# A change to a kernel

A Trainium2 kernel in Tile for eight cores. Each change is traced through the code before it is run; then its result is given, and at the end why.

## The inputs

From the reference program:

~~~python
D_MODEL = 1024
BATCH = 1
SEQ = 1024
DEPTH = 1
RET_HEADS = 4
RET_DK = 128
RET_DV = 256
RET_CHUNK = 128
GLA_HEADS = 4
GLA_DK = 128
GLA_DV = 256
GLA_RANK = 16
GLA_TAU = 16.0
GLA_LOG_GATE_MIN = -1.0
GLA_CHUNK = 64
SWA_Q_HEADS = 16
SWA_KV_HEADS = 4
SWA_HEAD_DIM = 64
SWA_WINDOW = 128
N_BRANCH = 3
BRANCH_WIDTH = RET_HEADS * RET_DV
D_FF = -(-8 * D_MODEL // (3 * 256)) * 256
NORM_EPS = 1e-6
GN_EPS = 1e-5
IN_SPLITS = (
    RET_HEADS * RET_DK, RET_HEADS * RET_DK, RET_HEADS * RET_DV, RET_HEADS * RET_DV,
    GLA_HEADS * GLA_DK, GLA_HEADS * GLA_DK, GLA_HEADS * GLA_DV, GLA_HEADS * GLA_DV, GLA_RANK,
    SWA_Q_HEADS * SWA_HEAD_DIM, SWA_KV_HEADS * SWA_HEAD_DIM, SWA_KV_HEADS * SWA_HEAD_DIM,
    N_BRANCH * D_MODEL,
)
D_IN = sum(IN_SPLITS)
kernel_name = "hybrid_retnet_gla_swa_gated_block"
_drawn_inputs = setup_float32
def setup_float32(seed: int = 0) -> dict:
    key = jax.random.key(0)
    ks = jax.random.split(key, 17)
    f32 = jnp.float32
    def nrm(k, shape, scale):
        return jax.random.normal(k, shape, f32) * scale
    def gain(k, n):
        return 1.0 + nrm(k, (DEPTH, n), 0.05)
    return {
        'x': nrm(ks[0], (BATCH, SEQ, D_MODEL), 1.0),
        'norm_mix_pre': gain(ks[1], D_MODEL),
        'norm_mix_post': gain(ks[2], D_MODEL),
        'w_in': nrm(ks[3], (DEPTH, D_MODEL, D_IN), D_MODEL ** -0.5),
        'ret_norm_w': gain(ks[4], RET_HEADS * RET_DV),
        'ret_norm_b': nrm(ks[5], (DEPTH, RET_HEADS * RET_DV), 0.02),
        'gla_w_alpha2': nrm(ks[6], (DEPTH, GLA_RANK, GLA_HEADS * GLA_DK), GLA_RANK ** -0.5),
        'gla_b_alpha': nrm(ks[7], (DEPTH, GLA_HEADS * GLA_DK), 0.1),
        'gla_norm_w': gain(ks[8], GLA_HEADS * GLA_DV),
        'attn_sinks': nrm(ks[9], (DEPTH, SWA_Q_HEADS), 0.5),
        'w_branch': nrm(ks[10], (DEPTH, N_BRANCH, BRANCH_WIDTH, D_MODEL), BRANCH_WIDTH ** -0.5),
        'w_out': nrm(ks[11], (DEPTH, D_MODEL, D_MODEL), D_MODEL ** -0.5),
        'norm_ffn_pre': gain(ks[12], D_MODEL),
        'norm_ffn_post': gain(ks[13], D_MODEL),
        'ffn_w_gate': nrm(ks[14], (DEPTH, D_MODEL, D_FF), D_MODEL ** -0.5),
        'ffn_w_up': nrm(ks[15], (DEPTH, D_MODEL, D_FF), D_MODEL ** -0.5),
        'ffn_w_down': nrm(ks[16], (DEPTH, D_FF, D_MODEL), D_FF ** -0.5),
    }
def setup_float32(seed=0):
    import zlib
    import numpy as np
    out = dict(_drawn_inputs(seed))
    spreads = {}
    factors = {'ret_norm_b': 4.897, 'attn_sinks': 3.247}
    for name, (base, spread) in spreads.items():
        noise = np.random.default_rng([zlib.crc32(name.encode()), seed]).standard_normal(out[name].shape)
        drawn = base * np.exp(spread * noise) if base else spread * noise
        out[name] = __import__('jax').numpy.asarray(drawn.astype(out[name].dtype))
    for name, factor in factors.items():
        out[name] = (out[name] * factor).astype(out[name].dtype)
    return out
def setup_inputs():
    return {k: jnp.asarray(v).astype(jnp.bfloat16) for k, v in setup_float32(0).items()}
~~~

## The kernel

This version passes the check below. Parts that the changes do not touch are left out, as marked.

~~~python
import math
import concourse.bass as bass
from concourse import mybir
from concourse.replica_groups import get_cc_xor_peer_info
F32 = mybir.dt.float32
BF16 = mybir.dt.bfloat16
I32 = mybir.dt.int32
U8 = mybir.dt.int8
ACT = mybir.ActivationFunctionType
ALU = mybir.AluOpType
AX = mybir.AxisListType
S = 1024
D = 1024
NT = 8
KD = 8
DFF = 2816
NF = DFF // 128
NEG = -1.0e30
GROUP = [list(range(8))]
C_GQ, C_GA, C_SQ, C_SK, C_GATE = 3072, 6144, 6160, 7184, 7696
KB = 1024
Z1 = 87 * KB
Z2 = 127 * KB
ZT = 177 * KB
TOP = 208 * KB - 160
OFF = {}
def _lay(start, items):
    for name, kb in items:
        OFF[name] = int(start)
        start += kb * KB
    return int(start)
_e = _lay(0, [("wbr0", 16), ("wbr2", 16), ("wbr1", 16), ("wout", 16), ("rcvg", 6), ("rcvs", 2),
              ("rcvl", 4), ("fin0", 1), ("fin1", 1), ("xoT", 2), ("wpost_e", 1), ("wpre2_e", 1), ("wpre2T", 0.03125), ("wpostT", 0.03125),
              ("scratch", 0.03125), ("wpost2", 1), ("fold", 0.5), ("ident", 0.25), ("ones", 0.25), ("mhalf", 0.03125),
              ("eps4", 0.03125), ("eps1", 0.03125), ("rq", 0.5), ("rb", 0.25)])
assert _e <= Z1
_lay(OFF["wout"], [("xo0", 1), ("xo1", 1), ("diag", 0.25)] + [(f"ho{i}", 0.5) for i in range(4)])
_lay(OFF["wbr1"], [("zm", 4), ("bcum", 4), ("junka", 2), ("junkv", 2)])
_e = _lay(Z1, [(f"hT{i}", 4) for i in range(4)] + [("wqk", 4), ("wvg", 8), ("wsq", 2), ("wskv", 2), ("wga", 0.5), ("wgt", 6), ("setup", 0.5)])
assert _e <= Z2
_e = _lay(Z2, [("vt", 4), ("ga_t", 4), ("gb_t", 4), ("sdec", 4), ("edec", 4), ("einv", 4),
               ("L", 8), ("P", 8), ("smask", 2), ("bias", 2), ("AT", 2), ("cmask", 0.5),
               ("sqT", 2), ("sv", 1), ("ob", 2), ("y", 2), ("qdT", 2), ("kiT", 2), ("skT", 2),
               ("msgg", 6), ("msgs", 2), ("lnw", 1.5), ("w_tmp", 1), ("dist", 1), ("dist_i", 1),
               ("ones_u", 1.5), ("w_eff", 1), ("b_eff", 0.5), ("th", 1), ("gs", 2)])
SMALL0, SMALL1 = _e, TOP
assert _e < TOP, _e
_lay(OFF["edec"], [("msgl", 4)])
_lay(OFF["AT"], [("wpre", 0.25)])
_lay(OFF["einv"], [("svT", 2)])
_lay(OFF["lnw"], [("st", 2)])
_lay(OFF["st"] + 2 * KB, [("PT", 4)])
assert OFF["PT"] + 4 * KB <= OFF["w_eff"]
_lay(OFF["smask"], [("kit", 2)])
_lay(OFF["y"], [("gaT", 2), ("alpha2", 0.25), ("ga_own", 0.25)])
_e = _lay(Z1, [(f"w{a}{i}", 8 if i < 5 else 4) for i in range(6) for a in "gu"])
assert _e <= ZT
_lay(OFF["wg0"], [("every0", 7), ("every1", 3.5), ("every2", 3.5)])
_lay(0, [(f"wd{i}", 8) for i in range(6)])
_e = _lay(ZT, [("mT", 2), ("ms", 4), ("mm2", 4), ("yw", 4), ("x1T", 2), ("x1f", 2), ("h2T", 2),
               ("hid", 5.5), ("sg", 2), ("n3", 0.0625)])
assert _e <= TOP, _e
_lay(OFF["yw"], [("ywT", 2), ("x1wT", 2)])
def input_shard_spec():
    head = ("core_b", "hbm")
    return {
        "x": (None, ("core_a", "core_b", "hbm"), None),
        "ret_norm_w": (None, head),
        "ret_norm_b": (None, head),
        "gla_norm_w": (None, head),
        "gla_w_alpha2": (None, None, head),
        "gla_b_alpha": (None, head),
        "attn_sinks": (None, ("core_a", "core_b", "hbm")),
    }
def kernel(tc, ins, outs):
    nc = tc.nc
    out = outs[0]
    pid_sp = nc.sync.partition_id()
    pid_dve = nc.vector.partition_id()
    x = ins["x"][0]
    w_in = ins["w_in"][0].rearrange("(k p) c -> p k c", p=128)
    with (
        tc.sbuf_pool(name="keep", bufs=1) as keep,
        tc.psum_pool(name="ps", bufs=1) as psp,
    ):
        small = [SMALL0]
        seen = {}
        def kt(shape, dt, name, bufs=1):
            free = math.prod(shape[1:]) * mybir.dt.size(dt)
            off = OFF.get(name, seen.get(name))
            if off is None:
                off = seen[name] = small[0]
                small[0] += -(-free // 32) * 32 * bufs
                assert small[0] <= SMALL1, (name, small[0])
            return keep.tile(shape, dt, name=name, tag=name, bufs=bufs, offset=off)
        def bank(shape, dt=F32, name="mm", tag="mm", bufs=8):
            return psp.tile(shape, dt, name=name, tag=tag, bufs=bufs)
        wbr = [None, None, None]
        ident = kt([128, 128], BF16, "ident")
        mhalf = kt([128, 8], F32, "mhalf")
        ones = kt([128, 128], BF16, "ones")
        eps4 = kt([128, 1], F32, "eps4")
        eps1 = kt([128, 1], F32, "eps1")
        msgg = kt([128, 8, 3, 128], BF16, "msgg")
        msgs = kt([128, 8, 128], BF16, "msgs")
        rcvg = kt([128, 24, 128], BF16, "rcvg")
        rcvs = kt([128, 8, 128], BF16, "rcvs")
        rcvl = kt([128, 8, 2, 128], BF16, "rcvl")
        xoT = kt([128, KD, 128], BF16, "xoT")
        wpostT = kt([128, KD], BF16, "wpostT")
        wpre2T = kt([128, KD], BF16, "wpre2T")
        wpost2 = kt([128, 512], BF16, "wpost2")
        fold = kt([128, 128], F32, "fold")
        hT = [kt([128, NT, 2, 128], BF16, f"hT{i}") for i in range(4)]
        def h_tile(k, t):
            return hT[k // 2][:, t, k % 2, :]
        def h_half(k, half):
            return hT[k // 2][:, half * 4 : half * 4 + 4, k % 2, :]
        gaT = kt([32, NT, 128], BF16, "gaT")
        ET = mybir.EngineType
        with (
            tc.manual_schedule(engines={ET.PE, ET.Activation, ET.DVE, ET.Pool, ET.SP}),
            tc.collective(
                replica_groups=GROUP,
                shared_outs=[rcvg[:], rcvs[:], rcvl[:], gaT[:]] + [piece[:] for piece in hT],
                sems=8,
            ) as cc,
        ):
            xo = [kt([128, 512], BF16, f"xo{h}") for h in range(2)]
            for h in range(2):
                nc.scalar.dma_start(out=xo[h][:], in_=x[:, h * 512 : (h + 1) * 512])
            wpre = kt([KD, 128], BF16, "wpre")
            nc.sync.dma_start(
                out=wpre[:], in_=ins["norm_mix_pre"][0].rearrange("(k p) -> k p", p=128)
            )
            wskv = kt([128, KD, 128], BF16, "wskv")
            wga = kt([128, KD, 32], BF16, "wga")
            nc.gpsimd.memset(wga[:], 0.0)
            kv_off = (pid_sp // 2) * 64
            for c in range(2):
                nc.sync.dma_start(
                    out=wskv[:, :, c * 64 : c * 64 + 64],
                    in_=w_in[:, :, bass.ds(C_SK + 256 * c + kv_off, 64)],
                )
            nc.sync.dma_start(out=wga[:, :, 0:16], in_=w_in[:, :, C_GA : C_GA + 16])
            wsq = kt([128, KD, 128], BF16, "wsq")
            nc.sync.dma_start(out=wsq[:], in_=w_in[:, :, bass.ds(C_SQ + pid_sp * 128, 128)])
            alpha2 = kt([32, 128], BF16, "alpha2")
            nc.gpsimd.memset(alpha2[:], 0.0)
            nc.sync.dma_start(out=alpha2[0:16, :], in_=ins["gla_w_alpha2"][0])
            balpha = kt([128, 1], BF16, "balpha")
            nc.sync.dma_start(out=balpha[:], in_=ins["gla_b_alpha"].rearrange("o p -> p o"))
            sink = kt([128, 2], BF16, "sink")
            nc.sync.dma_start(out=sink[:], in_=ins["attn_sinks"][0:1, :].to_broadcast([128, 2]))
            def after(ins, sent):
                tc.add_manual_dep(
                    ins.ins, sent.name,
                    mybir.DependencyInfo(
                        mybir.DependencyClass.Sync, mybir.DependencyReason.DATA
                    ),
                    reason="bulk loads behind the messages",
                )
            ones_f = kt([128, 128], BF16, "setup")
            nc.gpsimd.memset(ones_f[:], 1.0)
            nc.gpsimd.memset(mhalf[:], -0.5)
            nc.gpsimd.affine_select(
                out=ident[:], in_=ones_f[:], pattern=[[-1, 128]],
                compare_op=ALU.is_equal, fill=0.0, base=0, channel_multiplier=1,
            )
            scratch = kt([128, 1], F32, "scratch")
            nc.scalar.activation(scratch[:], ident[:, 0:1], ACT.Sqrt)
            smask = kt([128, NT, 128], BF16, "smask")
            nc.vector.memset(smask[:], 1.0)
            nc.vector.memset(smask[:, :, 0:1], 0.0)
            sv = kt([128, NT, 64], BF16, "sv")
            tab = kt([128, 7, 8], F32, "tab")
            nc.gpsimd.memset(tab[:], 0.0)
            nc.gpsimd.memset(tab[:, 0, 0:4], 1.0)
            nc.gpsimd.memset(tab[:, 1, 4:8], 1.0)
            nc.gpsimd.memset(tab[:, 3, 0:4], 1e-5)
            nc.gpsimd.memset(tab[:, 6, 0:4], 1e30)
            nc.gpsimd.memset(tab[:, 3, 4:8], 1e-6)
            rx = kt([128, 8], F32, "ssx")
            jk = kt([128, 512], BF16, "junka")
            nc.scalar.activation(jk[:], xo[0][:], ACT.Square, accum_out=rx[:, 0:1])
            jk = kt([128, 512], BF16, "junkv")
            nc.vector.scalar_tensor_tensor(
                out=jk[:], in0=xo[1][:], scalar=1.0, in1=xo[1][:], op0=ALU.mult, op1=ALU.mult,
                accum_out=rx[:, 1:2],
            )
            nc.gpsimd.tensor_scalar(rx[:, 2:3], rx[:, 0:1], 1.0 / D, 1e-6, ALU.mult, ALU.add)
            nc.scalar.activation(
                rx[:, 3:4], rx[:, 1:2], ACT.Sqrt, scale=1.0 / D, bias=rx[:, 2:3]
            )
            warm = bank([128, 512])
            for _ in range(4):
                nc.tensor.matmul(warm[:], lhsT=ident[:], rhs=smask[:, 0:4, :], start=True, stop=True)
            wpre_f = kt([128, KD], F32, "wpre_f")
            wps = bank([128, KD], BF16)
            nc.tensor.transpose(wps[:], wpre[:], ident[0:KD, 0:KD])
            diag = kt([128, 128], BF16, "diag")
            nc.vector.reciprocal(rx[:, 4:5], rx[:, 3:4])
            nc.vector.tensor_scalar_mul(diag[:], ident[:], rx[:, 4:5])
            nc.scalar.copy(wpre_f[:], wps[:])
            incx, hos = [], []
            for i in range(4):
                ho = kt([128, 2, 128], BF16, f"ho{i}")
                for j in range(2):
                    k = 2 * i + j
                    c = k % 4 * 128
                    tp = bank([128, 128])
                    nc.tensor.matmul(
                        tp[:], lhsT=xo[k // 4][:, c : c + 128], rhs=diag[:], start=True, stop=True
                    )
                    if j == 0:
                        nc.vector.tensor_scalar_mul(ho[:, j, :], tp[:], wpre_f[:, k : k + 1])
                    else:
                        nc.scalar.activation(
                            ho[:, j, :], tp[:], ACT.Copy, scale=wpre_f[:, k : k + 1]
                        )
                hos.append(ho)
            def send_h(i):
                incx.append(
                    cc.remote_dma_broadcast_einops(
                        hT[i][:], hos[i][:], remote_sem=cc.sems[3 + i],
                        repeat="R p k t -> S p R k t",
                    )
                )
            send_h(0)
            send_h(1)
            gps = bank([32, 128])
            for k in range(KD):
                nc.tensor.matmul(
                    gps[:], lhsT=wga[:, k, :], rhs=hos[k // 2][:, k % 2, :],
                    start=(k == 0), stop=(k == KD - 1),
                )
            ga_own = kt([32, 128], BF16, "ga_own")
            nc.vector.tensor_copy(ga_own[:], gps[:])
            inca = cc.remote_dma_broadcast_einops(
                gaT[:], ga_own[:], remote_sem=cc.sems[7], repeat="R p t -> S p R t"
            )
            send_h(2)
            sent = nc.cur_bb.bb.instructions[-1]
            send_h(3)
            cc.wait_inc(cc.sems[7], inca, acquire=[gaT[:]])
            for i in range(4):
                cc.wait_inc(cc.sems[3 + i], incx[i], acquire=[hT[i][:]])
            base_v = (pid_sp // 4) * 3072 + 1024 + (pid_sp % 4) * 256
            wvg = kt([128, KD, 2, 256], BF16, "wvg")
            for a in range(2):
                ld = nc.sync.dma_start(
                    out=wvg[:, :, a, :], in_=w_in[:, :, bass.ds(base_v + 1024 * a, 256)]
                )
                if a == 0:
                    after(ld, sent)
            lnw = kt([128, 3, 256], BF16, "lnw")
            for i, nm in enumerate(("ret_norm_w", "ret_norm_b", "gla_norm_w")):
                nc.sync.dma_start(out=lnw[:, i, :], in_=ins[nm][0:1, :].to_broadcast([128, 256]))
            base_sp = (pid_sp // 4) * 3072 + (pid_sp % 4) * 128
            wqk = kt([128, KD, 2, 128], BF16, "wqk")
            for a in (1, 0):
                nc.sync.dma_start(
                    out=wqk[:, :, a, :], in_=w_in[:, :, bass.ds(base_sp + 512 * a, 128)]
                )
            wgt = kt([128, KD, 3, 128], BF16, "wgt")
            nc.sync.dma_start(
                out=wgt[:].rearrange("p k n c -> p k (n c)"),
                in_=w_in[:, :, bass.ds(C_GATE + pid_sp * 384, 384)],
            )
            def proj(lhs_of_k, half, m=128):
                ps = bank([m, 512])
                for k in range(KD):
                    nc.tensor.matmul(
                        ps[:].rearrange("p (a c) -> p a c", a=4), lhsT=lhs_of_k(k),
                        rhs=h_half(k, half), start=(k == 0), stop=(k == KD - 1),
                    )
                return slice(half * 512, (half + 1) * 512), ps
            for h in range(2):
                tp = bank([128, 4, 128], BF16)
                for j in range(4):
                    nc.tensor.transpose(tp[:, j, :], xo[h][:, j * 128 : (j + 1) * 128], ident[:])
                nc.scalar.copy(xoT[:, h * 4 : h * 4 + 4, :], tp[:])
            for _ in range(1):
# ... lines 284 to 286 left out
            for c in range(2):
                fc = fold[:, c * 64 : c * 64 + 64]
                nc.gpsimd.tensor_add(fc, ident[:, 0:64], ident[:, 64:128])
                nc.gpsimd.tensor_scalar_mul(fc, fc, 1.0 / D)
            nc.gpsimd.memset(eps4[:], 4e-6)
            nc.gpsimd.memset(eps1[:], 1e-6)
            for h in range(4):
                nc.gpsimd.memset(tab[:, 2, h : h + 1], math.log1p(-(2.0 ** (-5 - h))))
# ... lines 295 to 313 left out
            nc.gpsimd.tensor_copy(dist[:], dist_i[:])
            bias = kt([128, 2, 256], F32, "bias")
            for a in range(2):
                nc.gpsimd.tensor_scalar_mul(bias[:, a, :], dist[:], cst[:, 4 + a : 5 + a])
            nc.gpsimd.affine_select(
                out=bias[:], in_=bias[:], pattern=[[0, 2], [-1, 256]],
                compare_op=ALU.is_ge, fill=NEG, base=128, channel_multiplier=1,
            )
            nc.gpsimd.affine_select(
                out=bias[:], in_=bias[:], pattern=[[0, 2], [1, 256]],
                compare_op=ALU.is_ge, fill=NEG, base=-1, channel_multiplier=-1,
            )
# ... lines 326 to 339 left out
            AT = kt([128, NT, 128], BF16, "AT")
# ... lines 341 to 346 left out
            def log_decay():
                for half in range(2):
                    ps = bank([128, 512])
                    sl = slice(half * 512, (half + 1) * 512)
                    nc.tensor.matmul(
                        ps[:], lhsT=alpha2[:],
                        rhs=gaT[:, half * 4 : half * 4 + 4, :].rearrange("p a c -> p (a c)"),
                        start=True, stop=True,
                    )
                    nc.vector.tensor_scalar(zm[:, sl], ps[:], zoff[:], -16.0, ALU.add, ALU.max)
                nc.scalar.activation(zm[:], zm[:], ACT.Exp, scale=-1.0)
                nc.scalar.activation(zm[:], zm[:], ACT.Ln, bias=1.0)
            for i in range(4):
                ks = (2 * i, 2 * i + 1)
                for pss, w in ((kps, wskv), (qps, wsq)):
                    for half in range(2):
                        for k in ks:
# ... lines 364 to 366 left out
                            )
                    if i == 3 and w is wskv:
                        for half in range(2):
                            sl = slice(half * 512, (half + 1) * 512)
# ... lines 371 to 378 left out
            def load_branch(n):
                wbr[n] = kt([128, KD, D], BF16, f"wbr{n}")
                nc.sync.dma_start(
                    out=wbr[n][:], in_=ins["w_branch"][0, n].rearrange("(k p) d -> p k d", p=128)
                )
# ... lines 384 to 394 left out
            def vg_proj(t):
                ps = bank([128, 2, 256])
                for k in range(KD):
                    nc.tensor.matmul(
                        ps[:].rearrange("p a c -> p (a c)"),
                        lhsT=h_tile(k, t),
                        rhs=wvg[:, k, :, :].rearrange("p a c -> p (a c)"),
                        start=(k == 0), stop=(k == KD - 1),
                    )
                return ps
            def vg_out(t, ps):
                nc.scalar.copy(vt[:, t, :], ps[:, 0, :])
                th = kt([128, 256], BF16, "th", bufs=2)
                nc.scalar.activation(th[:], ps[:, 1, :], ACT.Tanh, scale=0.5)
                gs = kt([128, 256], BF16, "gs", bufs=4)
                nc.vector.scalar_tensor_tensor(
                    out=gs[:], in0=th[:], scalar=1.0, in1=ps[:, 1, :],
                    op0=ALU.add, op1=ALU.mult,
                )
                nc.gpsimd.tensor_mul(ga_t[:, t, :], gs[:], w_eff[:])
                nc.gpsimd.tensor_mul(gb_t[:, t, :], gs[:], b_eff[:])
            class Window:
                def __init__(self, g):
                    self.g = g
                def scores(self):
                    g = self.g
                    self.L = kt([128, 8, 256], F32, "L")
                    self.P = kt([128, 8, 256], BF16, "P", bufs=2)
                    self.mx, self.nm, self.sm, self.es = (
                        kt([128, 8], F32, f"sw_{v}", bufs=2) for v in ("mx", "nm", "sm", "es")
                    )
                    for j2 in range(2):
                        pair = [bank([128, 2, 256]) for _ in range(2)]
                        k0s = [0 if g * 4 + j2 * 2 + jj > 0 else 128 for jj in range(2)]
                        for jj, k0 in enumerate(k0s):
                            n = g * 4 + j2 * 2 + jj
# ... lines 431 to 437 left out
                        for jj, k0 in enumerate(k0s):
                            for a in range(2):
                                i = 2 * (j2 * 2 + jj) + a
                                nc.vector.tensor_tensor_reduce(
                                    out=self.L[:, i, k0:], in0=pair[a][:, jj, k0:],
                                    in1=bias[:, a, k0:], scale=1.0, scalar=sink_f[:, a : a + 1],
                                    op0=ALU.add, op1=ALU.max, accum_out=self.mx[:, i : i + 1],
                                )
                        h4 = slice(j2 * 4, j2 * 4 + 4)
# ... lines 447 to 452 left out
                def exps(self, lo, hi):
                    for i in range(lo, hi):
                        k0 = 0 if self.g * 4 + i // 2 > 0 else 128
                        nc.scalar.activation(
                            self.P[:, i, k0:], self.L[:, i, k0:], ACT.Exp,
                            bias=self.nm[:, i : i + 1], accum_out=self.sm[:, i : i + 1],
                        )
                    if hi == 8:
                        nc.scalar.activation(self.es[:], self.es[:], ACT.Exp)
                def flip(self):
                    g = self.g
                    self.PT = kt([128, 8, 2, 128], BF16, "PT")
                    for j2 in range(2):
# ... lines 466 to 474 left out
                        if g == 0 and j2 == 0:
                            nc.scalar.copy(self.PT[:, 0:2, 1, :], pt[:, 0:2, 1, :])
                            nc.scalar.copy(self.PT[:, 2:4, :, :], pt[:, 2:4, :, :])
                        else:
                            nc.scalar.copy(self.PT[:, j2 * 4 : j2 * 4 + 4, :, :], pt[:])
                def values(self):
                    g = self.g
                    po = bank([128, 8, 64])
                    for i in range(8):
                        n = g * 4 + i // 2
                        for kb in range(0 if n > 0 else 1, 2):
                            nc.tensor.matmul(
                                po[:, i, :], lhsT=self.PT[:, i, kb, :], rhs=sv[:, n - 1 + kb, :],
                                start=(kb == 0 or n == 0), stop=(kb == 1),
                            )
                    nc.vector.tensor_add(self.sm[:], self.sm[:], self.es[:])
                    nc.vector.reciprocal(self.sm[:], self.sm[:])
                    self.ob = kt([128, 8, 64], BF16, "ob", bufs=2)
                    nc.vector.tensor_mul(
                        self.ob[:], po[:], self.sm[:].unsqueeze(2).to_broadcast([128, 8, 64])
                    )
                def emit(self):
                    pt = bank([128, 4, 128], BF16)
                    for j in range(4):
                        nc.tensor.transpose(
                            pt[:, j, :],
                            self.ob[:, 2 * j : 2 * j + 2, :].rearrange("p a d -> p (a d)"), ident[:],
                        )
                    nc.scalar.copy(msgs[:, self.g * 4 : (self.g + 1) * 4, :], pt[:])
# ... lines 504 to 550 left out
            def k_proj(half):
                sl, ps = proj(lambda k: wqk[:, k, 1, :], half)
                nc.vector.tensor_mul(kiT[:, sl], ps[:], einv[:, sl])
            def q_proj(half):
                sl, ps = proj(lambda k: wqk[:, k, 0, :], half)
                nc.vector.scalar_tensor_tensor(
                    out=qdT[:, sl], in0=ps[:], scalar=128.0 ** -0.5, in1=edec[:, sl],
                    op0=ALU.mult, op1=ALU.mult,
                )
# ... lines 560 to 575 left out
            def flip_k():
                pst = bank([128, NT, 128], BF16)
                for c in range(NT):
                    nc.tensor.transpose(pst[:, c, :], kiT[:, c * 128 : (c + 1) * 128], ident[:])
                nc.vector.tensor_copy(kit[:], pst[:])
            def intra(g):
                ps = bank([128, 4, 128])
                for j in range(4):
                    sl = slice((g * 4 + j) * 128, (g * 4 + j + 1) * 128)
                    nc.tensor.matmul(
                        ps[:, j, :], lhsT=kiT[:, sl], rhs=qdT[:, sl], start=True, stop=True
                    )
                nc.vector.copy_predicated(AT[:, g * 4 : (g + 1) * 4, :], cmask[:], ps[:])
            def state(c):
                ps = bank([128, 256])
                nc.tensor.matmul(ps[:], lhsT=kit[:, c, :], rhs=vt[:, c, :], start=True, stop=True)
                st = kt([128, 256], F32, "st", bufs=2)
                if c == 0:
                    nc.vector.tensor_copy(st[:], ps[:])
                else:
                    nc.vector.scalar_tensor_tensor(
                        out=st[:], in0=lin["st"][:], scalar=fs[:, c - 1 : c], in1=ps[:],
# ... lines 598 to 621 left out
            def head_stats(g):
                cs = slice(2 * g, 2 * g + 2)
                m2 = kt([128, 2], F32, "m2", bufs=2)
                nc.vector.scalar_tensor_tensor(
                    out=m2[:], in0=mv[:, cs, 0], scalar=sel_gla, in1=mv[:, cs, 0],
                    op0=ALU.mult, op1=ALU.mult,
                )
                nc.vector.scalar_tensor_tensor(
                    out=m2[:], in0=m2[:], scalar=eps_h, in1=mv[:, cs, 1],
                    op0=ALU.add, op1=ALU.add,
                )
                nc.gpsimd.tensor_tensor(rs[:, cs], m2[:], mhalf[:, 0:2], ALU.pow)
            def head_scale(g):
# ... lines 635 to 640 left out
                for j in range(2):
                    c = 2 * g + j
                    y = kt([128, 256], BF16, "y", bufs=4)
                    nc.scalar.activation(
                        y[:], lin[g][:, j, :], ACT.Identity,
                        bias=nmr[:, c : c + 1], scale=rs[:, c : c + 1],
                    )
                    lin["y", g].append(y)
            def head_gate(g):
                for j in range(2):
                    c, y = 2 * g + j, lin["y", g][j]
                    nc.vector.tensor_mul(y[:], y[:], ga_t[:, c, :])
                for j in range(2):
                    c, y = 2 * g + j, lin["y", g][j]
                    nc.vector.tensor_add(y[:], y[:], gb_t[:, c, :])
            def head_flip(g):
                tp = bank([128, 2, 2, 128], BF16)
                for j in range(2):
                    for b in range(2):
                        nc.tensor.transpose(
                            tp[:, j, b, :], lin["y", g][j][:, b * 128 : (b + 1) * 128], ident[:]
                        )
                nc.scalar.copy(msgl[:, 2 * g : 2 * g + 2, :, :], tp[:])
            def gates(n, half):
                _, ps = proj(lambda k: wgt[:, k, n, :], half)
                nc.scalar.activation(
                    msgg[:, half * 4 : (half + 1) * 4, n, :],
                    ps[:].rearrange("p (a c) -> p a c", a=4), ACT.Tanh, scale=0.5,
                )
            FG = [(0, 4), (4, 4), (8, 4), (12, 4), (16, 4), (20, 2)]
# ... lines 671 to 674 left out
            def load_ffn(i):
                f0, nf = FG[i]
                for d, v_, a in ((wg, vg, "g"), (wu, vu, "u")):
                    d[i] = kt([128, KD, nf * 128], BF16, f"w{a}{i}")
                    yield nc.sync.dma_start(out=d[i][:], in_=v_[:, :, f0 * 128 : (f0 + nf) * 128])
            def load_down(i):
                f0, nf = FG[i]
                wd[i] = kt([128, nf, D], BF16, f"wd{i}")
                return nc.sync.dma_start(out=wd[i][:], in_=vd[:, f0 : f0 + nf, :])
            wout = kt([128, KD, D], BF16, "wout")
            nc.sync.dma_start(
# ... lines 686 to 755 left out
        with tc.manual_schedule(engines={ET.PE, ET.Activation, ET.DVE, ET.Pool}):
            one = ident[:, 0:1]
            scratch = kt([128, 1], F32, "scratch")
            tc.keep_in_program_order(nc.scalar.activation(scratch[:], one, ACT.Sqrt))
            HT = 64
            halves = (slice(0, HT), slice(HT, 128))
            wpost_e = kt([128, KD, HT], BF16, "wpost_e")
            wpre2_e = kt([128, KD, HT], BF16, "wpre2_e")
            for e, w in ((wpost_e, wpostT), (wpre2_e, wpre2T)):
                tc.keep_in_program_order(
                    nc.gpsimd.tensor_copy(e[:], w[:].unsqueeze(2).to_broadcast([128, KD, HT]))
                )
            mT = kt([128, KD, 128], BF16, "mT")
            ms = kt([128, KD, 128], F32, "ms")
            x1T = kt([128, KD, 128], BF16, "x1T")
            h2T = kt([128, KD, 128], BF16, "h2T")
            lo4, hi4, all8 = slice(0, 4), slice(4, 8), slice(0, 8)
            def branch(n, ps, dbs, sl):
                for j, db in enumerate(range(dbs.start, dbs.stop)):
                    for k in range(KD):
                        rhs = rcvs[:, k, sl] if n == 2 else rcvl[:, n * 4 + k // 2, k % 2, sl]
                        nc.tensor.matmul(
                            ps[:, j, :], lhsT=wbr[n][:, k, db * 128 : (db + 1) * 128], rhs=rhs,
                            start=(k == 0), stop=(k == KD - 1),
                        )
            def gated(n, ps, dbs, sl, dst):
                nc.vector.scalar_tensor_tensor(
                    out=dst, in0=rcvg[:, n * 8 + dbs.start : n * 8 + dbs.stop, sl], scalar=1.0,
                    in1=ps, op0=ALU.add, op1=ALU.mult,
                )
            def product(n, row, dbs):
                ps = bank([128, 4, HT])
                branch(n, ps, dbs, row.sl)
                mm2 = kt([128, 4, HT], F32, "mm2", bufs=4)
                at = (slice(None), dbs, row.sl)
                def gate():
                    gated(n, ps[:], dbs, row.sl, mm2[:])
                def add():
                    if n == 0:
                        nc.gpsimd.tensor_add(ms[at], ms[at], mm2[:])
                    else:
                        nc.vector.tensor_add(mT[at], ms[at], mm2[:])
                return gate, add
            class Row:
                def __init__(self, a):
                    self.a, self.sl = a, halves[a]
                def w_out(self):
                    self.y = bank([128, KD, HT])
                    for ks in (range(0, 4), range(4, KD)):
                        for db in range(KD):
                            for k in ks:
                                nc.tensor.matmul(
                                    self.y[:, db, :], lhsT=wout[:, k, db * 128 : (db + 1) * 128],
                                    rhs=mT[:, k, self.sl], start=(k == 0 and db == 0),
                                    stop=(k == KD - 1 and db == KD - 1),
                                )
                def square(self, src):
                    self.sq = kt([128, KD, HT], BF16, "sg", bufs=2)
                    nc.scalar.activation(self.sq[:], src, ACT.Square)
                def mean(self, eps):
                    ps = bank([128, HT])
                    for k in range(KD):
                        nc.tensor.matmul(
                            ps[:], lhsT=ones[:], rhs=self.sq[:, k, :],
                            start=(k == 0), stop=(k == KD - 1),
                        )
                    self.q = kt([128, HT], F32, "rq", bufs=2)
                    nc.scalar.activation(self.q[:], ps[:], ACT.Sqrt, bias=eps[:])
                def rstd(self):
                    self.r = kt([128, HT], BF16, "rb", bufs=2)
                    with nc.allow_low_precision(reason="scales a bf16 row"):
                        nc.vector.reciprocal(self.r[:], self.q[:])
                def normed(self, out, x, n):
                    nc.vector.tensor_mul(
                        out, x, self.r[:].unsqueeze(1).to_broadcast([128, n, HT])
                    )
                def weigh(self):
                    self.square(self.y[:])
                    self.yw = kt([128, KD, HT], BF16, "ywT", bufs=2)
                    nc.vector.tensor_mul(self.yw[:], self.y[:], wpost_e[:])
                def residual(self):
                    x1 = x1T[:, :, self.sl]
                    self.rstd()
                    self.normed(self.yw[:], self.yw[:], KD)
                    nc.vector.tensor_add(x1, self.yw[:], xoT[:, :, self.sl])
                    self.square(x1)
                def weigh2(self):
                    self.x1w = kt([128, KD, HT], BF16, "x1wT", bufs=2)
                    nc.vector.tensor_mul(self.x1w[:], x1T[:, :, self.sl], wpre2_e[:])
                def finish(self):
                    self.rstd()
                    for ks in (lo4, hi4):
                        self.normed(h2T[:, ks, self.sl], self.x1w[:, ks, :], 4)
            for dbs in (lo4, hi4):
                ps = bank([128, 4, 128])
                branch(2, ps, dbs, slice(0, 128))
                gated(2, ps[:], dbs, slice(0, 128), ms[:, dbs, :])
            ra, rb = Row(0), Row(1)
            for n in (0, 1):
                for dbs in (lo4, hi4):
                    for step in product(n, ra, dbs):
                        step()
            ra.w_out()
            ra.weigh()
            for step in product(0, rb, lo4):
                step()
            ra.mean(eps4)
            g0, a0 = product(0, rb, hi4)
            g1, a1 = product(1, rb, lo4)
            ra.residual()
            g0()
            a0()
            g1()
            a1()
            g2, a2 = product(1, rb, hi4)
            g2()
            a2()
            ra.mean(eps1)
            ra.weigh2()
            rb.w_out()
            ra.finish()
            rb.weigh()
            hid = kt([128, NF, 128], BF16, "hid")
            class Group:
                def __init__(self, i, sl=slice(0, 128)):
                    self.i, self.sl, self.n = i, sl, sl.stop - sl.start
                    self.p = {}
                def mm(self, a):
                    w = (wg, wu)[a][self.i]
                    if self.n == 128:
                        self.p[a] = bank([128, 4, 128])
                    else:
                        if a == 0:
                            self.both = bank([128, 2, 4, self.n])
                        self.p[a] = self.both[:, a, :, :]
                    for j in range(FG[self.i][1]):
                        for k in range(KD):
                            nc.tensor.matmul(
                                self.p[a][:, j, :], lhsT=w[:, k, j * 128 : (j + 1) * 128],
                                rhs=h2T[:, k, self.sl], start=(k == 0), stop=(k == KD - 1),
                            )
                def act(self):
                    f0, nf = FG[self.i]
                    sg = kt([128, 4, self.n], BF16, "sg", bufs=2)
                    nc.scalar.activation(sg[:, 0:nf, :], self.p[0][:, 0:nf, :], ACT.Silu)
                    nc.vector.tensor_mul(
                        hid[:, f0 : f0 + nf, self.sl], sg[:, 0:nf, :], self.p[1][:, 0:nf, :]
                    )
            early = [Group(i, ra.sl) for i in (4, 1, 0)]
            early[0].mm(0)
            rb.mean(eps4)
            rb.residual()
            early[0].mm(1)
            early[1].mm(0)
            rb.weigh2()
            early[1].mm(1)
            rb.mean(eps1)
            rb.finish()
            early[2].mm(0)
            early[2].mm(1)
            for g in early:
                g.act()
            for i in (4, 1, 0):
                g = Group(i, rb.sl)
                for a in range(2):
                    g.mm(a)
                g.act()
            for i in (2, 3, 5):
                g = Group(i)
                for a in range(2):
                    g.mm(a)
                g.act()
            tc.keep_in_program_order(nc.scalar.activation(scratch[:], one, ACT.Sqrt))
            cuts = ((0, 384), (384, 512))
            class Last:
                def __init__(self, row):
                    self.sl = row.sl
                    self.ps = [bank([128, hi - lo]) for lo, hi in cuts]
                    self.r = kt([128, 4], F32, "n3", bufs=2)
                def residual(self):
                    tp = bank([128, 4, 128], BF16)
                    for k in range(KD):
                        c = k // 4 * 64
                        nc.tensor.transpose(tp[c : c + 64, k % 4, :], x1T[:, k, self.sl], ident[:])
                    self.x1 = kt([128, 512], BF16, "x1f", bufs=2)
                    nc.scalar.copy(self.x1[:], tp[:].rearrange("p j c -> p (j c)"))
                def mm(self, fr, u):
                    lo, hi = cuts[u]
                    for f in fr:
                        for c in range(2):
                            nc.tensor.matmul(
                                self.ps[u][c * 64 : c * 64 + 64, :], lhsT=hid[:, f, self.sl],
                                rhs=wd[f // 4][:, f % 4, c * 512 + lo : c * 512 + hi],
                                start=(f == 0), stop=(f == NF - 1),
                            )
                def square(self):
                    self.yw = kt([128, 512], F32, "yw", bufs=2)
                    for u, (lo, hi) in enumerate(cuts):
                        jk = kt([128, hi - lo], BF16, "sg", bufs=2)
                        nc.scalar.activation(
                            jk[:], self.ps[u][:], ACT.Square, accum_out=self.r[:, u : u + 1]
                        )
                        nc.vector.tensor_mul(
                            self.yw[:, lo:hi], self.ps[u][:], wpost2[:, lo:hi]
                        )
                def rstd(self):
                    ms_ = bank([128, 1])
                    for u in range(2):
                        nc.tensor.matmul(
                            ms_[:], lhsT=fold[:], rhs=self.r[:, u : u + 1],
                            start=(u == 0), stop=(u == 1),
                        )
                    nc.scalar.activation(self.r[:, 2:3], ms_[:], ACT.Sqrt, bias=eps1[:])
                    nc.vector.reciprocal(self.r[:, 3:4], self.r[:, 2:3])
                def out(self, tile):
                    for u in range(2):
                        us = slice(u * 256, u * 256 + 256)
                        nc.vector.scalar_tensor_tensor(
                            out=tile[:, us], in0=self.yw[:, us], scalar=self.r[:, 3:4],
                            in1=self.x1[:, us], op0=ALU.mult, op1=ALU.add,
                        )
            fin = [kt([128, 512], BF16, f"fin{i}") for i in range(2)]
            la, lb = Last(ra), Last(rb)
            la.residual()
            lb.residual()
            for last in (la, lb):
                f0 = 0
                if last is lb:
                    for u in range(2):
                        lb.mm(range(0, 6), u)
                    la.rstd()
                    la.out(fin[0])
                    f0 = 6
                for f in range(f0, NF - 4):
                    for u in range(2):
                        last.mm([f], u)
                for u in range(2):
                    last.mm(range(NF - 4, NF), u)
                last.square()
            lb.rstd()
            lb.out(fin[1])
        every = [kt([128, 7, w], BF16, f"every{i}") for i, w in enumerate((512, 256, 256))]
        sends = ((0, 0, 512), (1, 0, 256), (1, 256, 512))
        rows = out[0].rearrange("(r a t) d -> a t r d", a=2, t=64)
        with tc.collective(
            replica_groups=GROUP, shared_outs=[e[:] for e in every], sems=len(sends)
        ) as cc:
            for arm in tc.SwitchCoreId([ET.Pool]):
                rank = arm.logical % 8
                if rank == 0:
                    cc.wait_entry_barrier(synchronizes=[])
                    for h in range(len(sends)):
                        cc.wait_inc(cc.sems[h], 80, acquire=[every[h][:]])
                else:
                    peer = get_cc_xor_peer_info(arm.logical, rank, node_id_4=arm.node_id_4)
                    for h, (a, lo, hi) in enumerate(sends):
                        cc.remote_dma(
                            every[h][:, rank - 1, :], fin[a][:, lo:hi], remote_sem=cc.sems[h],
                            pid=peer.peer_pid, routing_id=peer.peer_routing_id,
                            dma_engine_mask=peer.peer_dma_mask,
                        )
            with tc.If(pid_sp == 0):
                for a in range(2):
                    for c in range(2):
                        ps, cs = slice(c * 64, c * 64 + 64), slice(c * 512, c * 512 + 512)
                        nc.sync.dma_start(out=rows[a, :, 0, cs], in_=fin[a][ps, :])
                    for h, (ah, lo, hi) in enumerate(sends):
                        for c in range(2 if ah == a else 0):
                            ps, cs = slice(c * 64, c * 64 + 64), slice(c * 512 + lo, c * 512 + hi)
                            nc.sync.dma_start(out=rows[a, :, 1:8, cs], in_=every[h][ps, :, :])
~~~

## The check

Each version is built for the chip and then run in the instruction-level simulator with its race detector on. The run must end, and the outputs must be finite and agree with the reference within bounds. A version can fail by a data race, a semaphore race, a deadlock, NaN or inf, wrong values, a read of memory that it has not written, or a refusal by the build. The simulator fills memory that was never written with NaN and refuses most reads of bytes that still belong to an earlier tile. Tile gives a tile its slot at its first write; tiles of one tag take their slots in the order in which the code first writes them, while other ready work may be reordered; a deadlock over slots is found when the kernel is built.

## Change 1, to the kernel above

~~~diff
--- before.py
+++ after.py
@@ -58,7 +58,7 @@
 _lay(OFF["wg0"], [("every0", 7), ("every1", 3.5), ("every2", 3.5)])
 _lay(0, [(f"wd{i}", 8) for i in range(6)])
 _e = _lay(ZT, [("mT", 2), ("ms", 4), ("mm2", 4), ("yw", 4), ("x1T", 2), ("x1f", 2), ("h2T", 2),
-               ("hid", 5.5), ("sg", 2), ("n3", 0.0625)])
+               ("hid", 5.5), ("sg", 2), ("n3", 0.03125), ("n3s", 0.0625)])
 assert _e <= TOP, _e
 _lay(OFF["yw"], [("ywT", 2), ("x1wT", 2)])
 def input_shard_spec():
@@ -110,7 +110,7 @@
         wpostT = kt([128, KD], BF16, "wpostT")
         wpre2T = kt([128, KD], BF16, "wpre2T")
         wpost2 = kt([128, 512], BF16, "wpost2")
-        fold = kt([128, 128], F32, "fold")
+        fold = kt([128, 128], BF16, "fold")
         hT = [kt([128, NT, 2, 128], BF16, f"hT{i}") for i in range(4)]
         def h_tile(k, t):
             return hT[k // 2][:, t, k % 2, :]
@@ -931,7 +931,8 @@
                 def __init__(self, row):
                     self.sl = row.sl
                     self.ps = [bank([128, hi - lo]) for lo, hi in cuts]
-                    self.r = kt([128, 4], F32, "n3", bufs=2)
+                    self.r = kt([128, 2], F32, "n3", bufs=2)
+                    self.s = kt([128, 2], BF16, "n3s", bufs=2)
                 def residual(self):
                     tp = bank([128, 4, 128], BF16)
                     for k in range(KD):
@@ -953,7 +954,7 @@
                     for u, (lo, hi) in enumerate(cuts):
                         jk = kt([128, hi - lo], BF16, "sg", bufs=2)
                         nc.scalar.activation(
-                            jk[:], self.ps[u][:], ACT.Square, accum_out=self.r[:, u : u + 1]
+                            jk[:], self.ps[u][:], ACT.Square, accum_out=self.s[:, u : u + 1]
                         )
                         nc.vector.tensor_mul(
                             self.yw[:, lo:hi], self.ps[u][:], wpost2[:, lo:hi]
@@ -962,16 +963,16 @@
                     ms_ = bank([128, 1])
                     for u in range(2):
                         nc.tensor.matmul(
-                            ms_[:], lhsT=fold[:], rhs=self.r[:, u : u + 1],
+                            ms_[:], lhsT=fold[:], rhs=self.s[:, u : u + 1],
                             start=(u == 0), stop=(u == 1),
                         )
-                    nc.scalar.activation(self.r[:, 2:3], ms_[:], ACT.Sqrt, bias=eps1[:])
-                    nc.vector.reciprocal(self.r[:, 3:4], self.r[:, 2:3])
+                    nc.scalar.activation(self.r[:, 0:1], ms_[:], ACT.Sqrt, bias=eps1[:])
+                    nc.vector.reciprocal(self.r[:, 1:2], self.r[:, 0:1])
                 def out(self, tile):
                     for u in range(2):
                         us = slice(u * 256, u * 256 + 256)
                         nc.vector.scalar_tensor_tensor(
-                            out=tile[:, us], in0=self.yw[:, us], scalar=self.r[:, 3:4],
+                            out=tile[:, us], in0=self.yw[:, us], scalar=self.r[:, 1:2],
                             in1=self.x1[:, us], op0=ALU.mult, op1=ALU.add,
                         )
             fin = [kt([128, 512], BF16, f"fin{i}") for i in range(2)]
@@ -986,11 +987,12 @@
                     la.rstd()
                     la.out(fin[0])
                     f0 = 6
-                for f in range(f0, NF - 4):
+                end = NF - (8 if last is lb else 4)
+                for f in range(f0, end):
                     for u in range(2):
                         last.mm([f], u)
                 for u in range(2):
-                    last.mm(range(NF - 4, NF), u)
+                    last.mm(range(end, NF), u)
                 last.square()
             lb.rstd()
             lb.out(fin[1])
~~~

### Trace

1. The hunks, in order.
 - Layout: `n3` goes from 0.0625 to 0.03125 KiB, and `n3s` (0.0625 KiB) is added after it.
 - `fold` becomes BF16 under the same name and offset.
 - `Last.__init__`: `self.r` shrinks to `[128, 2]` F32, and `self.s` `[128, 2]` BF16, tag `n3s`, two bufs, is added.
 - `square`: `accum_out` now goes to `self.s`.
 - `rstd`: the matmul's rhs is `self.s`; root and reciprocal move to `self.r` columns 0 and 1.
 - `out`: the scalar is `self.r[:, 1:2]`.
 - Final loop: the point where `u` becomes the outer loop moves from 18 to 14 for `lb`. No semaphore changes.

2. Where do `n3` and `n3s` lie? From ZT = 177 KiB, the items before them sum to 2+4+4+4+2+2+2+5.5+2 = 27.5, so `n3` starts at 204.5 KiB and `n3s` at 204.5 KiB + 32 bytes, ending 96 bytes past 204.5 KiB. TOP is 208 KiB − 160 bytes, so over 3 KiB remain. In the first phase the same addresses are inside `gs` (203 to 205 KiB), whose readers are the first-phase `tensor_mul` calls on Pool; the old `n3` stood in the same tile.

3. Do two bufs of `n3` fit in 32 bytes? A buf holds 2 × 4 = 8 bytes, and `kt`'s own rounding for unplaced names is `-(-free // 32) * 32 * bufs`. With 32-byte slots, `n3` slot 1 occupies bytes 32 to 63 from 204.5 KiB, the same bytes as `n3s` slot 0. So `lb.r` shares an address with `la.s`, if slots are assigned in first-write order. The layout promises less room than two padded slots need; the lifetimes have to decide.

4. Order of first writes in the code: `la.square` writes `la.s` (`n3s` slot 0); `la.rstd` writes `la.r` (`n3` slot 0, bytes 0 to 7); `lb.square` writes `lb.s` (`n3s` slot 1, bytes 64 to 67); `lb.rstd` writes `lb.r`. The only readers of `la.s` are the two matmuls of `la.rstd`, run inside the `lb` trip after `lb.mm(range(0, 6), u)`. `lb.r` is first written by the Sqrt in `lb.rstd`, after both loops, because `accum_out` no longer touches `r`. That Sqrt also needs `ms_` from `lb`'s fold matmuls, which come after `la`'s on TensorE; the Trainium skill's TensorE page states matmuls start and complete in program order. The old tile is therefore read out before the new one is written, by a true data chain. No read follows the overwriting, and `la.s`'s release does not depend on `lb.r`, so no slot cycle arises.

5. Had `r` still taken the accumulator output, `lb.square` would have written the shared bytes; it still comes after `la.rstd` in program order, and the new code moves that write later. With smaller slots than 32 bytes there is no overlap at all. Either stride closes.

6. Are all operand bytes written? `self.s` columns 0 and 1 are written in `square` for u = 0 and 1; `rstd` reads exactly those. `self.r` column 0 is written by Sqrt, column 1 by reciprocal, and `out` reads column 1. The old columns 2 and 3 have no remaining printed reader. The sends read `fin`, whose writer `out` keeps its shape.

7. `fold` in BF16: Pool adds two slices of `ident` (0 or 1) and scales by 1/1024. Row p, column q gets 1/1024 where p and q agree modulo 64. Both 0 and 2^-10 are exact in bf16. The tile takes 256 of the 512 bytes reserved. The printed matmul that reads it now has bf16 on both sides, so no mixed pair of fp32 and bf16 arises. Lines 284 to 286 are left out, and nothing is assumed of them.

8. Is a `[128, 1]` bf16 moving operand legal? It starts at byte 0 or 2 of the slot, a multiple of two, which is the SBUF page's alignment rule. Output `ms_` is F32 in one bank; `start=(u == 0)` clears, u = 1 adds.

9. Is a bf16 `accum_out` legal on ScalarE? It is a write to SBUF, so the PSUM word rule does not apply. The Trainium skill's DVE page names int32 as rejected for accumulator reads, and the skill does not say that bf16 is refused on ScalarE. The kernel wraps one bf16 reciprocal in `nc.allow_low_precision`, so a builder check on low-precision results exists; the new `accum_out` in `square` has no such wrapper. Whether that check reaches an activation's accumulator is not shown by a printed line. The new reciprocal still writes F32 and needs none. This stays open as a build risk.

10. Values: the ScalarE table page says the accumulator adds fp32 results, so rounding to bf16 happens once at the end, at most 2^-9 relative per partial sum. A mean of four such positive sums keeps that bound; the root halves it to about 0.1 percent. `out` is BF16, whose own rounding is of similar size. Scale, 1/1024 and `eps1` are unchanged. This closes wrong values.

11. Final loop. `la`: `end` = 18; f = 0 to 17 alternate, then 18 to 21 per `u`. `lb`: f = 0 to 5 for u = 0, then u = 1; f = 6 to 13 alternate; then 14 to 21 for u = 0, then for u = 1. Each bank gets every f once, 22 trips, start at 0 and stop at 21. `wd[f // 4]` goes to 5, index 1 at f = 21, in a group of 2. The two c halves write partitions 0 to 63 and 64 to 127, separate quadrants, so one `start` does not clear the other.

12. Can `lb.square` collide with TensorE? It reads `ps[0]` once u = 0 ends while TensorE may write `ps[1]`: two tiles of tag `mm`, each padded to a bank. The ScalarE and VectorE reads of one `ps[u]` are in the order Tile makes for a same-bank pair. `jk` on tag `sg` keeps its shape and rotation. No new wait was removed.

13. Weighing: the riskiest new access is the write of `lb.r` over `la.s`, closed by the fold matmuls' order in `la.rstd` and `lb.rstd`. What remains is the builder's attitude to a bf16 accumulator output, possible but unsupported by any line. The forecast is a pass, with a build refusal as the main alternative.

Verdict before the run: it passes the check (chance of passing: 69 in 100).

### Result

The version was refused by the build.

~~~text
ValueError: Not accumulating in float32! This might be a precision bug. Fix or silence `with nc.allow_low_precision(reason=...):`
~~~

## Trying a fix

Step 9 left this open. The refusal, though it names no line, fits `accum_out=self.s[:, u : u + 1]`, bf16. The other printed `accum_out` tiles are F32. The sums need F32 `self.r` first, then one rounding copy into `self.s`, which keeps the bf16 fold.

~~~diff
--- before.py
+++ after.py
@@ -955,9 +955,10 @@
                         jk = kt([128, hi - lo], BF16, "sg", bufs=2)
                         nc.scalar.activation(
-                            jk[:], self.ps[u][:], ACT.Square, accum_out=self.s[:, u : u + 1]
+                            jk[:], self.ps[u][:], ACT.Square, accum_out=self.r[:, u : u + 1]
                         )
                         nc.vector.tensor_mul(
                             self.yw[:, lo:hi], self.ps[u][:], wpost2[:, lo:hi]
                         )
+                    nc.vector.tensor_copy(self.s[:], self.r[:])
                 def rstd(self):
                     ms_ = bank([128, 1])
~~~

The accumulator output is F32 again, and the plain copy fills both bf16 columns before the fold reads them. The root overwrites `self.r` only after the matmuls that need the copy. `lb.r` may share bytes with `la.s` and is now written in `lb.square`, still after `la.rstd` has read `la.s`. Space is unchanged. One bf16 rounding per sum should stay within bounds; a hidden second build objection is the lesser risk. Chance of passing: 88 in 100.

The patched version passed the check.

The run confirms that F32 sums satisfy the build, and the patched version, which was not run on a chip, passes. The patch cures the fault and keeps the bf16 fold and the new loop split, at the price of one VectorE copy per `Last` and the accumulator output back on `self.r`. Giving `n3` 0.0625 KiB again would end the possible sharing of bytes with `n3s`.

## Why change 1 failed

The builder checks the dtype of an activation's accumulator output: a bf16 one is refused where no `nc.allow_low_precision` is open. The rule comes from the message, and the place is borne out by the repair, which moved that one operand back to F32 and passed. Before the change the output was `self.r`, an F32 tile, so the check had nothing to refuse.

On a chip. The build refuses this version, so no program exists and nothing reaches a chip.

The trace in hindsight. Step 9 reached the right line and left it open: "Whether that check reaches an activation's accumulator is not shown by a printed line." Step 13 then called the refusal "unsupported by any line" and forecast a pass. A printed line, which step 9 had itself cited, spoke for it: the kernel wraps the bf16 reciprocal in `Row.rstd` with `nc.allow_low_precision(reason="scales a bf16 row")`. If a plain bf16 reciprocal needs that wrapper, a bf16 accumulator without one is at least as suspect.

Step 10's bound is too small by a factor of two. Bf16 keeps 8 significant bits, so rounding to nearest errs by up to 2^-8 relative, and the root halves that to 2^-9, about 0.2 percent. Its conclusion still holds: the patched version also rounds each partial sum once to bf16, and it passed.

Step 4 rightly places the first write of `lb.r` in `lb.rstd` for change 1. In the patched version it is in `lb.square`, the case that step 5 had weighed: it still follows the reads of `la.s` in `la.rstd`. The layout of step 3, with its possible slot overlap, is unchanged there.

To carry over. When a change moves an activation's `accum_out` from an F32 tile to a BF16 one, expect the build to refuse it outside `nc.allow_low_precision`; accumulate in F32 and round with a separate copy where a bf16 operand is wanted.
